# A change to a kernel

A Trainium2 kernel in Tile. Each change is traced through the code before it is run; then its result is given, and at the end why.

## The inputs

From the reference program:

~~~python
D_MODEL = 1024
BATCH = 1
SEQ = 512
DEPTH = 1
SSD_EXPAND = 2
SSD_D_INNER = SSD_EXPAND * D_MODEL
SSD_HEAD_DIM = 64
SSD_N_HEADS = SSD_D_INNER // SSD_HEAD_DIM
SSD_N_GROUPS = 4
SSD_D_STATE = 128
SSD_CONV = 4
SSD_CHUNK = 128
SSD_CONV_DIM = SSD_D_INNER + 2 * SSD_N_GROUPS * SSD_D_STATE
ATT_HEAD_DIM = 64
ATT_N_HEADS = D_MODEL // ATT_HEAD_DIM
ATT_N_KV = 4
ATT_WINDOW = 128
ATT_BLOCK = 128
ATT_SCALE = ATT_HEAD_DIM ** -0.5
ROPE_THETA = 500000.0
ROPE_DIM = ATT_HEAD_DIM // 4
MOE_N_GROUPS = 8
MOE_EXPERTS_PER_GROUP = 8
MOE_N_EXPERTS = MOE_N_GROUPS * MOE_EXPERTS_PER_GROUP
MOE_TOP_K = 2
MOE_D_FF = 256
MOE_BLOCK = 128
RMS_EPS = 1e-6
COL_Z = SSD_D_INNER
COL_XBC = SSD_CONV_DIM
COL_DT = SSD_N_HEADS
COL_Q = ATT_N_HEADS * ATT_HEAD_DIM
COL_K = ATT_N_KV * ATT_HEAD_DIM
COL_V = ATT_N_KV * ATT_HEAD_DIM
COL_GATE = D_MODEL
IN_COLS = COL_Z + COL_XBC + COL_DT + COL_Q + COL_K + COL_V + 2 * COL_GATE
DEPTH_2 = 2
N_META = 16
BLOCK_Q = 128
SB_HEADS = 16
EPS = 1e-6
def setup_inputs(seed=0):
    out = dict(first_inputs(seed))
    for name, value in second_inputs(seed + 1).items():
        if name != "x":
            out[name + "_2"] = value
    return out
def setup_inputs(seed=0):
    import zlib
    import numpy as np
    out = dict(_drawn_inputs(seed))
    spreads = {}
    factors = {'ssd_norm_g': 2.845,
     'q_norm_g': 8.0,
     'k_norm_g': 7.701,
     'sinks': 64.0,
     'b_router_group': 4.063,
     'b_router_expert': 4.328,
     'kv_norm_g_2': 2.823,
     'kv_k_norm_g_2': 6.59,
     'b_norm_g_2': 5.737,
     'b_q_norm_g_2': 5.703,
     'b_subln_g_2': 3.027}
    for name, (base, spread) in spreads.items():
        noise = np.random.default_rng([zlib.crc32(name.encode()), seed]).standard_normal(out[name].shape)
        drawn = base * np.exp(spread * noise) if base else spread * noise
        out[name] = __import__('jax').numpy.asarray(drawn.astype(out[name].dtype))
    for name, factor in factors.items():
        out[name] = (out[name] * factor).astype(out[name].dtype)
    return out
~~~

## The kernel

This version passes the check below. Parts that the changes do not touch are left out, as marked.

~~~python
import math
from contextlib import ExitStack, contextmanager
import numpy as np
import concourse.bass as bass
import concourse.tile as tile
from concourse import mybir
F32 = mybir.dt.float32
F32R = mybir.dt.float32r
BF16 = mybir.dt.bfloat16
I32 = mybir.dt.int32
AF = mybir.ActivationFunctionType
ALU = mybir.AluOpType
AX = mybir.AxisListType
# ... lines 14 to 18 left out
T2 = 528
EPS = 1e-6
NEG = -1.0e30
C_ID, C_TRI, C_SWA, C_DIFF, C_SBM, C_SBL, C_LT, C_IOTA = 0, 128, 256, 512, 640, 768, 896, 1024
# ... lines 23 to 55 left out
class K:
    def __init__(self, ctx, tc, I, O):
        self.ctx, self.tc, self.nc, self.I, self.O = ctx, tc, tc.nc, I, O
# ... lines 59 to 70 left out
        self.ident = self.c[:, C_ID:C_ID + 128]
# ... lines 72 to 80 left out
    NS, slot = 44, 516
    CAP, GE = 48, 5
    NRAW, NSPL = 3, 2
    mn = 0
    def S(self, dt=F32, name="s"):
        return self.act.tile([128, self.slot], dt, tag="s", bufs=self.NS, name=name)
# ... lines 87 to 90 left out
    def P(self, tag="m", bufs=6, name="pm"):
        return self.ps.tile([128, 512], F32, tag=tag, bufs=bufs, name=name)
    def pin(self, ins):
        return self.tc.keep_in_program_order(ins)
# ... lines 95 to 103 left out
    def PD(self):
        self.pd_n += 1
        if (0, self.pd_n % 3 == 0, self.pd_n % 4)[self.wide]:
            return self.P(name="pd")
        return self.P(tag="d", bufs=2, name="pd")
# ... lines 109 to 113 left out
    def load_split(self, src, w, K=8, g=None):
        *_, W = self.split_steps(self.load(src, w), w, K, g)
        return W
    def split_steps(self, raw, w, K=8, g=None):
# ... lines 118 to 130 left out
        self.units = units
# ... lines 132 to 152 left out
        W, p = self.unit
        for _ in p:
# ... lines 155 to 171 left out
    def mm3(self, out, ah, al, bh, bl, K=8, start=True, stop=True):
        for _ in self.mm3s(out, ah, al, bh, bl, K, K, start, stop):
            pass
    def mm3s(self, out, ah, al, bh, bl, K, step, start=True, stop=True):
# ... lines 176 to 183 left out
    def mm(self, *a, **kw):
        self.nc.tensor.matmul(*a, **kw)
    @contextmanager
    def in_order(self, *engines):
        nc, pin = self.nc, self.pin
# ... lines 189 to 200 left out
    def evac(self, out, in_, scale=None):
        self.evac_n += 1
        if not self.evac_n % 2:
            self.nc.scalar.activation(out, in_, AF.Copy, scale=1.0 if scale is None else scale)
        elif scale is None:
            self.nc.vector.tensor_copy(out, in_)
        else:
            self.nc.vector.tensor_scalar(out, in_, scale, None, op0=ALU.mult)
    def rsqrt(self, out, ss, scale, n, name="rs", rows=128):
        nc = self.nc
        w, bufs = (8, 4) if n <= 8 else (80, 2)
# ... lines 212 to 220 left out
        self.nc.gpsimd.dma_start(t, bass.AP(tensor=src.tensor, offset=src.offset, ap=[[0, 128], [1, w]]))
# ... lines 222 to 245 left out
        nc, tc, I = self.nc, self.tc, self.I
# ... lines 247 to 320 left out
        acc = [[None] * 2 for _ in range(4)]
# ... lines 322 to 348 left out
        for _ in self.ssd_out(3, self.last_norm, acc):
# ... lines 350 to 381 left out
        nc, sm, I = self.nc, self.sm, self.I
# ... lines 383 to 405 left out
        rows = slice(t * 128, (t + 1) * 128)
# ... lines 407 to 417 left out
    def h2_split(self, N, t0, t1):
        nc = self.nc
        for t in range(t0, t1):
            for h in N["h2"][t]:
                hi, lo = self.X("h2h"), self.X("h2l")
# ... lines 423 to 450 left out
        nc.vector.tensor_reduce(m, v, axis=AX.X, op=ALU.max)
        nc.vector.tensor_tensor(ix, v, bc(m), op=ALU.is_equal)
        nc.vector.scalar_tensor_tensor(ix, ix, -float(n), io, op0=ALU.mult, op1=ALU.add)
        nc.vector.tensor_reduce(f, ix, axis=AX.X, op=ALU.min)
        nc.vector.tensor_tensor(oh, ix, bc(f), op=ALU.is_equal)
        return m, oh, f
    def router(self):
        nc, pool, rt, CAP = self.nc, self.mt, self.rt, self.CAP
        lg = self.lg
        V = nc.vector
        T = lambda shape, name, dt=F32: rt.tile(shape, dt, name=name)
        K = lambda shape, name, dt=F32: pool.tile(shape, dt, name=name)
# ... lines 463 to 471 left out
        V.tensor_reduce(el, el4, axis=AX.X, op=ALU.add)
        v1, oh1, f1 = self.first_max(el, 8, "a")
        el2 = T([128, 4, 8], "el2")
        V.scalar_tensor_tensor(el2, oh1, NEG, el, op0=ALU.mult, op1=ALU.add)
        v2, oh2, f2 = self.first_max(el2, 8, "b")
        oh = T([128, 4, 8], "oh12")
        V.tensor_tensor(oh, oh1, oh2, op=ALU.add)
# ... lines 479 to 483 left out
        pp, pc = self.P(), self.P()
# ... lines 485 to 499 left out
        jk = lambda: self.mp.tile([128, 512], F32, tag="lo", bufs=2, name="jk").rearrange("p (k t e) -> p k t e", k=2, t=4)
# ... lines 501 to 506 left out
        eid, rank, slot = T([128, 8], "eid"), K([128, 8], "rank"), K([128, 8], "slot")
        self.slot_of = slot
# ... lines 509 to 513 left out
        V.tensor_scalar(slot, rank, float(CAP), 8192.0, op0=ALU.is_ge, op1=ALU.mult)
        V.tensor_tensor(eid, eid, rank, op=ALU.add)
        V.tensor_tensor(slot, slot, eid, op=ALU.add)
        slots = K([128, 8, 16], "slots")
        self.slots = [slots[:, 4 * k:4 * k + 4] for k in range(2)]
        V.scalar_tensor_tensor(slots, self.iota[:, 0:16].unsqueeze(1).to_broadcast([128, 8, 16]), -float(CAP * self.GE), bc(slot, 16, 8), op0=ALU.mult, op1=ALU.add)
        yield
        V = self.PV
# ... lines 522 to 531 left out
        pw = self.P()
        for i, (A, B) in enumerate(ab):
            self.pin(nc.tensor.matmul(pw[0:64 + CAP, 0:64], lhsT=A, rhs=B, start=i == 0, stop=i == 7))
        self.idx = K([64 + CAP, 64], "idx", I32)
# ... lines 536 to 543 left out
        V.tensor_reduce(pg, e, axis=AX.X, op=ALU.add)
        V.reciprocal(pg, pg)
        V.tensor_scalar(s, e2, 1.0, None, op0=ALU.add)
        V.reciprocal(s, s)
        gw = self.gw = [K([128, 4], "gw0"), K([128, 4], "gw1")]
        V.tensor_tensor(gw[0], s, pg, op=ALU.mult)
        V.tensor_tensor(gw[1], gw[0], e2, op=ALU.mult)
    def slot_rows(self, out, v, f):
        V = self.PV
        V.tensor_scalar(f, v, 0.0, 1.0e6, op0=ALU.is_equal, op1=ALU.mult)
        V.scalar_tensor_tensor(f, f, self.half[0:64 + self.CAP], v, op0=ALU.add, op1=ALU.add)
        V.tensor_copy(out, f)
    def moe(self):
        nc, tc, I, CAP = self.nc, self.tc, self.I, self.CAP
        V = nc.vector
        pool = tc.tile_pool
        with pool(name="mt", bufs=1) as self.mt, pool(name="mr", bufs=1) as self.mr, pool(name="mp", bufs=1) as self.mp:
            cs = self.mt.tile([128, NALL - NCONST], F32, name="iota")
            nc.sync.dma_start(cs, I["consts"][:, NCONST:])
# ... lines 563 to 568 stand in the diff
            self.xgs = [self.mp.tile([128, 8, GE, CAP], F32, tag="xg", bufs=2, name="xg") for _ in range(2)]
            self.sgs = [self.mp.tile([128, 256], F32, tag="sg", bufs=2, name="sg") for _ in range(2)]
            self.ys = [self.mp.tile([128, 512], F32, tag="ys", bufs=3, name="ys") for _ in range(3)]
            for x in self.sgs + self.ys:
# ... lines 573 to 590 left out
            for e in range(64):
# ... lines 592 to 616 left out
                if e == 1:
                    self.full = nc.values_load(self.mxi[0:1, 0:1], min_val=0, max_val=512,
# ... lines 619 to 625 stand in the diff
                    mt = self.mp.tile([16, 1024], F32, tag="perm", bufs=2, name="meta")
                    nc.sync.dma_start(mt, I["meta"])
                if e == 59:
# ... lines 629 to 631 left out
                    hT = [self.hp.tile([128, T2], F32, tag="h", bufs=8, name="hT") for _ in range(8)]
# ... lines 633 to 641 left out
                    x2 = [self.cb.tile([128, 2048], F32, name="x2a"), self.st_tile("wl")]
# ... lines 643 to 663 stand in the diff
                            for k in range(2):
                                V.scalar_tensor_tensor(x2[t][:, c], ys[t][:, 1024 * k + 512 * i:1024 * k + 512 * i + 512], self.gw[k][:, t:t + 1], x2[t][:, c],
# ... lines 666 to 675 left out
    def a_units(self):
        W = self.I["a_w_o"]
        return [(self.I["a_w_qkv"][i + hg], 2048, 8) for hg in range(4) for i in (0, 4, 8)] + [(W[u][:, :1280], 1280, 5) for u in range(4)] \
            + [(W[u][:, 1280:], 768, 3) for u in range(4)]
# ... lines 680 to 707 stand in the diff
        wd = [self.moe_raw(e + x, 2) for x in range(2)]
        for m in range(2):
            p = self.P()
            for f in range(2):
                for x in range(2):
                    self.pin(nc.tensor.matmul(p[64 * x:64 * x + 64, :], lhsT=hz[j][:, x, f], rhs=wd[x][:, 1024 * f + 512 * m:1024 * f + 512 * m + 512],
                                              start=f == 0, stop=f == 1))
            c = slice(512 * m, 512 * m + 512)
            self.split_to(self.ysp[j][:, 0, c], self.ysp[j][:, 1, c], p, self.last_w[:, j:j + 1])
# ... lines 717 to 733 left out
    def group(self, g):
        nc, CAP, GE = self.nc, self.CAP, self.GE
        V = self.PV
        perm = self.mp.tile([128, 4, 256], F32R, tag="perm", bufs=2, name="perm")
# ... lines 738 to 741 left out
        V = nc.vector
        xg = self.xgs[g % 2]
        def rows(k, p):
            p3 = p.rearrange("p (k c) -> p k c", k=2)[:, :, 0:CAP * GE]
            self.evac(xg[:, k:k + 2].rearrange("p k e c -> p k (e c)"), p3)
        if not g:
            for k0 in (0, 4):
                pp = [self.P() for _ in range(2)]
# ... lines 750 to 767 left out
    def overflow(self):
        nc, tc, I, CAP = self.nc, self.tc, self.I, self.CAP
        NB, NM = 1024 // CAP + 1, 511 // CAP + 1
        V = nc.vector
        pa, tab, ph, pq, py, po = [self.P() for _ in range(6)]
        w = self.mp.tile([128, 4, 256], F32R, tag="perm", bufs=2, name="ow").rearrange("p a b -> p (a b)").bitcast(F32)
        hid = self.mp.tile([128, 256], F32, tag="lo", bufs=2, name="ohid")[0:CAP]
        hT = self.mp.tile([128, 2 * CAP], F32, tag="hT", bufs=2, name="ohT")
        idx = self.c[:, C_IOTA:C_IOTA + 64]
        S = 64 + CAP
        with tc.If(self.full > CAP):
            with tc.tile_pool(name="ov", bufs=1, side="right") as ov:
                T = lambda shape, name, dt=F32: ov.tile(shape, dt, name=name)
# ... lines 781 to 803 left out
                for k in range(2):
                    m, bp, pp = T([128, 4], f"om{k}"), T([128, 4], f"obp{k}"), T([128, 4], f"opp{k}")
# ... lines 806 to 821 left out
                rows = T([S, NB], "orow", I32)
# ... lines 823 to 828 left out
                with tc.For_i(0, n, 1) as i:
                    ex = nc.values_load(ebi[0:1, bass.ds(i, 1)], engines=[ET.SP], min_val=0, max_val=63,
                                        skip_runtime_bounds_check_because="an expert's number")
                    rc = ov.tile([S, 1], I32, name="orc")
                    V.tensor_copy(rc, rows[:, bass.ds(i, 1)])
                    perm = [ov.tile([128, CAP], F32, tag="opm", bufs=4, name="opm") for _ in range(4)]
# ... lines 835 to 849 left out
                    for j in range(2):
                        for k in range(8):
                            if k % 4 == 0:
                                nc.sync.dma_start(w, I["w_moe"][bass.ds(ex, 1), j, :, 256 * k:256 * k + 1024].rearrange("o p c -> (o p) c"))
                            nc.tensor.matmul(ph[0:CAP, 256 * j:256 * j + 256], lhsT=xt[:, k * CAP:(k + 1) * CAP], rhs=w[:, k % 4 * 256:k % 4 * 256 + 256],
                                             start=k == 0, stop=k == 7)
                    nc.scalar.activation(hid, ph[0:CAP, 0:256], AF.Silu)
                    V.tensor_tensor(hid, hid, ph[0:CAP, 256:512], op=ALU.mult)
                    for f in range(2):
                        nc.tensor.transpose(pq[:, f * CAP:(f + 1) * CAP], hid[:, f * 128:(f + 1) * 128], self.ident[0:CAP, 0:CAP])
                    V.tensor_copy(hT, pq[:, :2 * CAP])
                    for f in range(2):
                        nc.sync.dma_start(w, I["w_moe"][bass.ds(ex, 1), 2, :, 1024 * f:1024 * f + 1024].rearrange("o p c -> (o p) c"))
                        for m in range(2):
                            nc.tensor.matmul(py[64 * m:64 * m + CAP, :], lhsT=hT[:, f * CAP:(f + 1) * CAP], rhs=w[:, 512 * m:512 * m + 512], start=f == 0, stop=f == 1)
# ... lines 865 to 873 stand in the diff
        return self.ring[self.mn % len(self.ring)] if self.mn < 171 else ("mr", self.NMP)
    def moe_load(self, n):
        for _ in range(n):
            e, j = self.morder.pop(0)
            raw = self.moe_tile()
            self.pin(self.nc.sync.dma_start(raw, self.I["w_moe"][e, j]))
# ... lines 880 to 884 left out
    def moe_raw(self, e, j):
        while (e, j) not in self.mw:
            self.moe_load(1)
        return self.mw.pop((e, j))
# ... lines 889 to 893 left out
    def expert_l(self, e, p):
        CAP = self.CAP
        sg = self.sgs[e % 2]
        lo = self.mp.tile([128, 256], F32, tag="lo", bufs=2, name="lo")[64:64 + CAP]
# ... lines 898 to 900 left out
    def expert_t(self, sg, hz=None):
        nc, CAP = self.nc, self.CAP
        pt = self.P()
        for f in range(2):
            self.pin(nc.tensor.transpose(pt[:, f * 128:f * 128 + 128], sg[:, f * 128:(f + 1) * 128], self.ident))
        if hz is not None:
            self.evac(hz[:, :, 0:CAP], pt[:, 0:256].rearrange("p (f c) -> p f c", f=2)[:, :, 0:CAP])
            return
        hT = self.mp.tile([128, 2 * CAP], F32, tag="hT", bufs=2, name="hT")
        self.evac(hT.rearrange("p (f c) -> p f c", f=2), pt[:, 0:256].rearrange("p (f c) -> p f c", f=2)[:, :, 0:CAP])
        return hT
    def expert_d(self, hT, e):
        nc, CAP = self.nc, self.CAP
        wd = self.moe_raw(e, 2)
        py = self.P()
        for f in range(2):
            for m in range(2):
                self.pin(nc.tensor.matmul(py[64 * m:64 * m + CAP, :], lhsT=hT[:, f * CAP:(f + 1) * CAP],
                                          rhs=wd[:, 1024 * f + 512 * m:1024 * f + 512 * m + 512], start=f == 0, stop=f == 1))
# ... lines 920 to 926 stand in the diff
        self.PV.tensor_copy(pf, posi)
# ... lines 928 to 984 left out
        at = self.S(name="acT")
# ... lines 986 to 990 left out
        V = nc.vector
# ... lines 992 to 1018 left out
        S = []
# ... lines 1020 to 1038 left out
    def swa_qk(self, dq, kd, kv, qc, kc, out):
        nc = self.nc
        V = nc.vector
# ... lines 1042 to 1047 left out
        ks, kl = [self.S(F32R, name=x)[:, :512] for x in ("ks", "kl")]
        self.split_to(ks, kl, p, kc)
        yield
        qs = []
        for j in (2 * kv, 2 * kv + 1):
            p = turn(lambda t: dq[t][j // 4][:, j % 4 * 128:(j % 4 + 1) * 128])
            for par in range(2):
                s = self.S(F32R, name="qs")[:, :512]
                a, o = slice(64 * par, 64 * par + 64), slice(64 - 64 * par, 128 - 64 * par)
                nc.scalar.activation(s[a], p[a], AF.Copy, scale=qc[a])
                V.scalar_tensor_tensor(s[o], p[a], qc[a], s[a].bitcast(F32), op0=ALU.mult, op1=ALU.subtract)
                qs.append(s)
            yield
        out += [ks, kl, qs]
    def swa_scores(self, S, kv, n, mask, snk):
# ... lines 1063 to 1065 left out
        x0 = max(n - 1, 0) * 128
        qs = slice(n * 128, (n + 1) * 128)
        ks, kl, qq = S
        pp = []
# ... lines 1070 to 1081 stand in the diff
        for par in range(2):
            s = self.S(name="sc")
            sv = s[:, :512].rearrange("p (i k) -> p i k", i=2)
            pv = pp[par].rearrange("p (i k) -> p i k", i=2)
            for i in range(2):
                nc.vector.tensor_tensor_reduce(sv[:, i, :nk], pv[:, i, :nk], mask[:, k0:], 1.0, NEG, op0=ALU.add, op1=ALU.max, accum_out=mx[:, par * 2 + i:par * 2 + i + 1])
# ... lines 1088 to 1093 left out
        nc.vector.tensor_tensor(es.rearrange("p (a i) -> p a i", a=2), sk, mx2, op=ALU.subtract)
        nc.vector.tensor_scalar(nm, mx, -1.0, None, op0=ALU.mult)
        nc.scalar.activation(es, es, AF.Exp)
        for par in range(2):
# ... lines 1098 to 1102 left out
        for par in range(2):
# ... lines 1104 to 1107 left out
    def swa_turn(self, kv, n, sc):
        nc = self.nc
        w = []
        for hf in range(2 if n else 1):
            pt = self.P()
            for j in range(4):
                par, i = j // 2, j % 2
# ... lines 1115 to 1118 left out
    def swa_values(self, dq, kv, n, w):
        nc = self.nc
        qs = slice(n * 128, (n + 1) * 128)
# ... lines 1122 to 1135 left out
    def dense_x(self, conv, u0, u1, W=()):
# ... lines 1137 to 1180 left out
    def dense_g(self):
        nc = self.nc
        gate_d = self.gate_d
        for which in range(2):
            for n in range(4):
                wh, wl = self.load_split(self.I["w_gate_in"][4 * which + n], 2048)
                for t in range(4):
                    ts = slice(t * 128, (t + 1) * 128)
# ... lines 1189 to 1195 left out
    def attn_out(self, ya):
# ... lines 1197 to 1209 left out
        for n in range(4):
            wh, wl = self.load_split(self.I["w_attn_out"][n], 2048)
            for t in range(4):
# ... lines 1213 to 1216 left out
                ts = slice(t * 128, (t + 1) * 128)
# ... lines 1218 to 1222 left out
    def ssd_out(self, g, st, acc):
        nc = self.nc
        yh, yl, rg = st["yh"], st["yl"], st["rg"]
        for n in range(2):
# ... lines 1227 to 1229 left out
            for t in range(4):
                ts = slice(t * 128, (t + 1) * 128)
# ... lines 1232 to 1251 left out
        V = self.PV
# ... lines 1253 to 1266 left out
        V = nc.vector
# ... lines 1268 to 1403 left out
        py = self.P()
# ... lines 1405 to 1446 left out
    def ssd_rms(self, st):
        nc, sm = self.nc, self.sm
        sq = st.pop("sq")
# ... lines 1450 to 1456 left out
    def block2(self, hT):
        pool = self.tc.tile_pool
        with pool(name="cp2", bufs=1) as self.cp, pool(name="sm2", bufs=1) as self.sm, \
                pool(name="actx", bufs=1) as self.actx, pool(name="act2", bufs=1) as self.act:
# ... lines 1461 to 1467 stand in the diff
        with self.tc.tile_pool(name="la", bufs=1) as self.la:
# ... lines 1469 to 1474 left out
    def norm_begin(self, g, d=None, cols=(0, T2)):
        return {"g": g, "d": d, "xs": ([], []), "acc": [None, None], "cols": slice(*cols)}
# ... lines 1477 to 1497 left out
    def norm_end(self, N, tiles, row=True):
        nc, sm = self.nc, self.sm
        V = nc.vector
        c = N["cols"]
        acc = N["acc"][0]
        V.tensor_tensor(acc[:, c], acc[:, c], N["acc"][1][:, c], op=ALU.add)
# ... lines 1504 to 1518 left out
        rc = sm.tile([128, 5], F32, tag="rmrc", bufs=2, name="rmrc")[:, :n]
# ... lines 1520 to 1541 left out
    def proj_tok(self, *a):
        for _ in self.proj_tok_s(*a):
            pass
# ... lines 1545 to 1549 left out
        for x, _ in enumerate(self.mm3s(p[0:b - a, :256], lambda k: xh[k][:, a:b], lambda k: xl[k][:, a:b], lambda k: wh[:, k], lambda k: wl[:, k], 8, 4)):
# ... lines 1551 to 1554 left out
    def layer_a(self, hT, g, g1):
        V = self.nc.vector
# ... lines 1557 to 1564 left out
        def late():
            r["k"], r["c"] = self.norm_end(N, self.KB)
# ... lines 1567 to 1572 stand in the diff
        heads = [(hg, j) for hg in range(4) for j in range(4)]
        with self.in_order("tensor"):
# ... lines 1575 to 1632 left out
        V = self.nc.vector
# ... lines 1634 to 1649 left out
    def qkv(self, hg, xs, r, out, late=None):
        for nm, base in (("q", 0), ("k", 4)):
            W = self.take()
            out[nm] = []
            for i in range(2):
                t = self.H8(nm + "T")
                out[nm].append(t)
                def done(s, p):
                    if r:
                        self.nc.vector.tensor_tensor(t[:, s[0]:s[1]], p, r[nm][:, s[0]:s[1]], op=ALU.mult)
                    else:
                        self.evac(t[:, s[0]:s[1]], p)
# ... lines 1662 to 1667 left out
        W = self.take()
        v = [self.S(F32R, name="v")[:, :512].rearrange("p (h x d) -> p x h d", h=4, x=2) for _ in self.KB]
        rc = r["c"]
        for b, tl in enumerate(self.KB):
            n = tl[1] - tl[0]
            def done(p):
                h, l = [v[b][0:n, x] for x in range(2)]
                self.split_to(h, l, p.rearrange("p (h d) -> p h d", h=4), rc[0:n, b:b + 1])
            self.proj_tok(W, xs, tl, done)
            self.tick()
# ... lines 1678 to 1691 stand in the diff
        yield
        nc.scalar.activation(ks[a], k[a], AF.Copy)
        nc.scalar.activation(ks[o], k[a], AF.Copy)
        nc.gpsimd.tensor_tensor(kl[a], k[a], ks[a].bitcast(F32), op=ALU.subtract)
    def zero_tail(self, i):
        if i == 0:
            w = [self.la.tile([128, 512], F32R, tag="w", bufs=2, name=x) for x in ("wzh", "wzl")]
# ... lines 1699 to 1703 left out
    def sb_steps(self, sets, heads, need, begin):
# ... lines 1705 to 1718 left out
        while s < 3 * len(heads) or any(x >= s for x in todo):
# ... lines 1720 to 1722 left out
            if t < len(heads):
# ... lines 1724 to 1734 left out
                if j == 0 and i == 1:
                    at(s, 0.5, self.sb_scores_last, S)
                    at(s + LW, 3, self.sb_weights, S, "last")
# ... lines 1738 to 1740 left out
            for _, _, f, a in sorted(todo.pop(s, []), key=lambda x: x[:2]):
# ... lines 1742 to 1746 left out
                next(more, None)
# ... lines 1748 to 1754 stand in the diff
        at = []
        for i in tiles:
# ... lines 1757 to 1763 stand in the diff
        z = self.S(name="zs")
# ... lines 1765 to 1767 left out
        self.evac(z[:, 0:x], p[:, 0:x])
        self.sb_soft(S, (j, tiles[0]), z, c, at)
    def sb_soft(self, S, key, z, n, at):
# ... lines 1771 to 1773 left out
        nc.vector.tensor_scalar(d[:, :n], z[:, :n], 40.0, 0.0, op0=ALU.subtract, op1=ALU.max)
# ... lines 1775 to 1779 left out
        z, t, d, n, at = S.pop(("z", key))
# ... lines 1781 to 1789 left out
        return bass.AP(tensor=x.tensor, offset=x.offset + s * (n - 1), ap=ap[:-1] + [[-s, n]])
# ... lines 1791 to 1804 left out
    def sb_turn(self, S, j, i):
        p = self.P()
        T = lambda c, w, k: self.nc.tensor.transpose(p[:, 128 * c:128 * c + 128], w[:, 128 * k:128 * k + 128], self.ident)
# ... lines 1808 to 1899 left out
    def mlp(self, hT, N, layer):
        nc, I = self.nc, self.I
        V = nc.vector
        last = layer == 1
# ... lines 1904 to 1910 left out
        for c in range(4):
            hid = ([], [])
            for u in range(4):
                W = self.load_split(I["mlp_w_in"][layer, 4 * c + u], 2048)
                for i in range(2):
# ... lines 1916 to 1919 left out
                    def done(s, p):
                        a, b = s[0] - off, s[1] - off
                        nc.scalar.activation(r[:, a:b], p, AF.Relu)
                        V.scalar_tensor_tensor(r[:, a:b], p, 0.0, r[:, a:b], op0=ALU.max, op1=ALU.mult)
# ... lines 1924 to 1926 left out
                if c == 0 and u == 1:
                    rb, rc = self.norm_end(N, tl, not last)
                    del N
                    if last:
                        V.tensor_tensor(rc, rc, rc, op=ALU.mult)
                    else:
# ... lines 1933 to 1935 left out
                        acc = [self.S(name="acc") for _ in range(8)]
                if last and c == 0 and u == 2:
                    acc = [[self.S(name="acc")[:, :512] for _ in range(2)] for _ in range(4)]
                    for t, (a, b) in enumerate(tl):
                        for i in range(2):
                            p = self.P()
                            for k in range(4):
                                nc.tensor.transpose(p[:, k * 128:(k + 1) * 128], hT[4 * i + k][:, a:b], self.ident)
                            self.evac(acc[t][i], p)
# ... lines 1945 to 1959 stand in the diff
                        d, h = acc[k], hT[k]
                        def done(s, p):
                            x = slice(*s)
                            if c == 0:
                                self.evac(d[:, x], p)
                            elif c < 3:
                                V.tensor_tensor(d[:, x], p, d[:, x], op=ALU.add)
                            else:
                                V.tensor_tensor(d[:, x], p, r2[:, x], op=ALU.mult)
                        for _ in self.proj_T(W, hid, i, spans, done):
# ... lines 1970 to 1979 left out
    def layer_b(self, N, bg, kvg, g1):
        nc, I = self.nc, self.I
        V = nc.vector
# ... lines 1983 to 2019 left out
        def need(g):
            while g in fills:
                self.rest([fills.pop(0)])
# ... lines 2023 to 2025 left out
            yield from self.out_proj(I["b_w_o"], 0, 4, oh, ol, ho, ((0, 256), (256, 512)), 16)
# ... lines 2027 to 2032 stand in the diff
            qk = {0: self.diff_split(qT[0], kT[0])}
            qT[0] = kT[0] = None
            yield 2
            def step():
                h, i, w = todo.pop(0)
# ... lines 2038 to 2042 left out
            def norm():
                if outs and next(outs[0], 1):
                    outs.pop(0)
                    if len(oh) == 4:
                        fills.append(out_early())
            for h in range(8):
                if h == 4:
                    need(names[2])
                if h not in qk:
                    qk[h] = self.diff_split(qT[h], kT[h])
                    qT[h] = kT[h] = None
                for i in range(4):
                    todo.append((h, i, self.diff_scores(h, i, *qk[h], lam)))
                    if i == 1 and h not in (3, 7):
                        qk[h + 1] = self.diff_split(qT[h + 1], kT[h + 1])
                        qT[h + 1] = kT[h + 1] = None
                    yield 1.5 if h < 4 else 0.6
                    norm()
# ... lines 2061 to 2066 stand in the diff
                norm()
            while outs:
# ... lines 2069 to 2074 left out
        N = self.norm_begin(g1, cols=(16, T2))
# ... lines 2076 to 2078 left out
    def v_tok(self, u, xs, r, vt, g):
        V = self.nc.vector
        rc = r["c"]
        W = self.load_split(self.I["kv_w"][4 + u], 2048, g=g)
        for b, tl in enumerate(self.XT):
# ... lines 2084 to 2086 left out
            def done(p):
                V.tensor_scalar(vt[b][u // 2][0:n, (u % 2) * 256:(u % 2) * 256 + 256], p, rc[0:n, b:b + 1], None, op0=ALU.mult)
            yield from self.proj_tok_s(W, xs, tl, done)
    def lam_cols(self):
        nc, sm, I = self.nc, self.sm, self.I
        V = nc.vector
# ... lines 2093 to 2098 left out
        V.tensor_reduce(s, pr, axis=AX.X, op=ALU.add)
# ... lines 2100 to 2102 left out
        V.tensor_scalar(lam, lam, init, None, op0=ALU.add)
# ... lines 2104 to 2106 left out
    def qk_proj(self, wsrc, half, xs, tiles, tk, g, prep, late=None):
        for b in tiles:
            tk.append(self.S(name="tk")[:, :512])
        tiles = list(tiles)
        for u in range(2):
            W = self.load_split(wsrc[2 * half + u], 2048, g=g)
            for b, tl in enumerate(tiles):
                n = tl[1] - tl[0]
                def done(p):
                    self.evac(tk[b][0:n, u * 256:u * 256 + 256], p)
# ... lines 2117 to 2121 left out
    def qk_prep(self, tk, tiles, half, r, gain, outT, rc0, shift):
        nc, sm = self.nc, self.sm
        V = nc.vector
# ... lines 2125 to 2132 left out
        for b, tl in enumerate(tiles):
# ... lines 2134 to 2140 left out
            V.tensor_reduce(ss, sq.rearrange("p (h d) -> p h d", d=64), axis=AX.X, op=ALU.add)
            rs = sm.tile([128, 8], F32, tag="qrs", bufs=4, name="drs")[0:n]
            self.rsqrt(rs, ss, r["c2"][0:n, x:x + 1], 8, rows=n)
# ... lines 2144 to 2149 left out
            turn(b)
            yield 1
# ... lines 2152 to 2166 stand in the diff
        L = 16 + 128 * (i + 1)
        spans = [(0, L)] if L <= 512 else [(0, 256), (256, L)]
# ... lines 2169 to 2173 left out
        dd = sm.tile([128, 2], F32, tag="ddd", bufs=3, name="ddd")
        ps = {}
# ... lines 2176 to 2185 stand in the diff
                    V.tensor_tensor(p[:, b - a - 128:b - a], p[:, b - a - 128:b - a], mask, op=ALU.add)
                V.tensor_reduce(mx[:, m, x:x + 1], p[:, :b - a], axis=AX.X, op=ALU.max)
        if ns == 2:
            V.tensor_reduce(nm, mx, axis=AX.X, op=ALU.max, negate=True)
# ... lines 2190 to 2192 left out
        for m in range(2):
            for x, (a, b) in enumerate(spans):
                nc.scalar.activation(pr[m][:, a:b], ps[m, x][:, :b - a], AF.Exp, bias=nm[:, m:m + 1], accum_out=ds[:, m, x:x + 1])
        if ns == 2:
            V.tensor_reduce(dd, ds, axis=AX.X, op=ALU.add)
# ... lines 2198 to 2204 left out
    def diff_T(self, h, i, w):
# ... lines 2206 to 2209 left out
        qs = slice(i * 128, (i + 1) * 128)
# ... lines 2211 to 2219 left out
        V = nc.vector
# ... lines 2221 to 2240 left out
        V.scalar_tensor_tensor(r, t, 1.5, r, op0=ALU.add, op1=ALU.mult)
# ... lines 2242 to 2249 left out
def units(w, width=256):
    K, N = w.shape
    return np.ascontiguousarray(
        w.reshape(K // 128, 128, N // width, width).transpose(2, 1, 0, 3)).reshape(N // width, 128, -1)
def layout(i):
# ... lines 2255 to 2298 left out
    a["a_w_qkv"] = units(f("a_w_qkv_2")[0])
    a["a_w_o"] = units(f("a_w_o_2")[0])
    a["kv_w"] = units(f("kv_w_2"))
    a["kv_k_g"] = f("kv_k_norm_g_2").reshape(128)
    a["b_w_q"] = units(f("b_w_q_2")[0])
    a["b_q_g"] = f("b_q_norm_g_2").reshape(128)
    a["b_lambda"] = f("b_lambda_2").reshape(256)
# ... lines 2306 to 2312 stand in the diff
        k = K(ctx, tc, I, O)
# ... lines 2314 to 2327 left out
~~~

## The check

Each version is built for the chip and then run in the instruction-level simulator with its race detector on. The run must end, and the outputs must be finite and agree with the reference within bounds. A version can fail by a data race, a semaphore race, a deadlock, NaN or inf, wrong values, a read of memory that it has not written, or a refusal by the build. The simulator fills memory that was never written with NaN and refuses most reads of bytes that still belong to an earlier tile. Tile gives a tile its slot at its first write; tiles of one tag take their slots in the order in which the code first writes them, while other ready work may be reordered; a deadlock over slots is found when the kernel is built.

## Change 1, to the kernel above

~~~diff
--- before.py
+++ after.py
@@ -563,6 +563,7 @@
             self.iota, self.slotc, self.half = cs[:, 0:256], cs[:, C_SLOT - NCONST:C_SLOT - NCONST + 128], cs[:, C_HALF - NCONST:C_HALF - NCONST + 1]
             self.lastc = cs[:, C_LAST - NCONST:C_LAST - NCONST + 256]
             self.moe_load(len(self.ring) - 3)
+            self.scattered = []
             self.y_d = self.dr.tile([2048, 512], F32, name="y_d")
             GE = self.GE
             NG = -(-64 // GE)
@@ -619,7 +620,7 @@
                                                skip_runtime_bounds_check_because="a token goes to an expert once at most")
                 if e == 2:
                     for j in range(60, 64):
-                        self.scatter(self.ys[2], self.idx[:, j:j + 1])
+                        self.scatter(self.ys[2], self.idx[:, j:j + 1], 1)
                 if e == 4:
                     self.overflow()
                 if e == 56:
@@ -643,21 +644,23 @@
                     x2 = [x2[t // 2][:, t % 2 * 1024:t % 2 * 1024 + 1024] for t in range(4)]
                     for t in range(4):
                         nc.sync.dma_start(x2[t], self.x2_d[t * 128:(t + 1) * 128])
+                if e == 57:
+                    self.last_rows()
                 if e == 60:
                     pm = self.P()
                     for k in range(8):
                         self.pin(nc.tensor.transpose(pm[:, k * 16:(k + 1) * 16], mt[:, k * 128:(k + 1) * 128], self.ident[0:16, 0:16]))
                     for k in range(8):
                         nc.scalar.activation(hT[k][:, 0:16], pm[:, k * 16:(k + 1) * 16], AF.Copy)
-                    self.last_rows()
                 if e == 61:
                     ys = []
                     for t in range(4):
                         ys.append(self.st_tile(("raw", "raw", "wh", "raw")[t]))
                         if t == 0:
                             self.ahead(self.a_units())
-                        nc.sync.dma_start(ys[t].rearrange("p (k c) -> p k c", k=2),
-                                          self.y_d.rearrange("(k t p h) c -> t p k (h c)", k=2, t=4, h=2)[t])
+                        y = nc.sync.dma_start(ys[t].rearrange("p (k c) -> p k c", k=2),
+                                              self.y_d.rearrange("(k t p h) c -> t p k (h c)", k=2, t=4, h=2)[t])
+                        self.after(y, self.scattered)
                     for t in range(4):
                         for i in range(2):
                             c = slice(512 * i, 512 * i + 512)
@@ -680,28 +683,19 @@
     def last_rows(self):
         nc = self.nc
         V = self.PV
-        Q = []
-        for k in range(2):
-            Q.append(self.mp.tile([128, 4, 256], F32, tag="perm", bufs=2, name="lastq"))
-            for t in range(4):
-                V.tensor_scalar(Q[k][:, t], self.lastc, self.slot_of[:, 4 * k + t:4 * k + t + 1], None, op0=ALU.is_equal)
-        pp = [self.P() for _ in range(2)]
-        pw = self.P()
-        for j in range(2):
-            c = slice(128 * j, 128 * j + 128)
-            for t in range(4):
-                for k in range(2):
-                    self.pin(nc.tensor.matmul(pp[j][:, 128 * t:128 * t + 128], lhsT=Q[k][:, t, c], rhs=self.ident, start=t == 0 and k == 0, stop=t == 3 and k == 1, skip_group_check=True))
-        for j in range(2):
-            c = slice(128 * j, 128 * j + 128)
-            for t in range(4):
-                for k in range(2):
-                    self.pin(nc.tensor.matmul(pw[:, j:j + 1], lhsT=Q[k][:, t, c], rhs=self.gw[k][:, t:t + 1], start=t == 0 and k == 0, stop=t == 3 and k == 1))
+        Q, Q1 = [self.mp.tile([128, 4, 256], F32, tag="perm", bufs=2, name="lastq") for _ in range(2)]
+        for t in range(4):
+            for k, x in enumerate((Q, Q1)):
+                V.tensor_scalar(x[:, t], self.lastc, self.slot_of[:, 4 * k + t:4 * k + t + 1], self.gw[k][:, t:t + 1], op0=ALU.is_equal, op1=ALU.mult)
+            V.tensor_tensor(Q[:, t], Q[:, t], Q1[:, t], op=ALU.add)
         self.last_w = self.mt.tile([128, 2], F32, name="lastw")
-        nc.vector.tensor_copy(self.last_w, pw[:, 0:2])
         self.last_p = self.mp.tile([128, 2, 512], F32R, tag="perm", bufs=2, name="lastp")
         for j in range(2):
-            self.evac(self.last_p[:, j], pp[j])
+            p = self.P()
+            for t in range(4):
+                self.pin(nc.tensor.transpose(p[:, 128 * t:128 * t + 128], Q[:, t, 128 * j:128 * j + 128], self.ident))
+            V.tensor_reduce(self.last_w[:, j:j + 1], p, axis=AX.X, op=ALU.add)
+            V.tensor_scalar(self.last_p[:, j], p, 0.0, None, op0=ALU.is_gt)
     def expert_pair(self, hz, j):
         nc = self.nc
         e = 60 + 2 * j
@@ -865,9 +859,18 @@
                     for m in range(2):
                         V.tensor_copy(y[64 * m:64 * m + CAP], py[64 * m:64 * m + CAP])
                     self.scatter(y, rc)
-    def scatter(self, y, rows):
-        self.nc.gpsimd.indirect_dma_start(out=self.y_d[:, :], out_offset=bass.IndirectOffsetOnAxis(ap=rows, axis=0), in_=y[0:64 + self.CAP], in_offset=None,
-                                          bounds_check=2047, oob_is_err=False)
+    def after(self, ins, others):
+        for x in others:
+            self.tc.add_manual_dep(ins.ins, x.ins.name, mybir.DependencyInfo(mybir.DependencyClass.Sync, mybir.DependencyReason.DATA), reason="rows")
+    def scatter(self, y, rows, free=0):
+        x = self.nc.gpsimd.indirect_dma_start(out=self.y_d[:, :], out_offset=bass.IndirectOffsetOnAxis(ap=rows, axis=0), in_=y[0:64 + self.CAP], in_offset=None,
+                                              bounds_check=2047, oob_is_err=False)
+        if free:
+            for o in self.scattered:
+                self.tc.declare_no_dep(x.ins, o.ins, reason="the rows of two blocks are disjoint")
+            if len(self.scattered) > 3:
+                self.after(x, [self.scattered.pop(0)])
+            self.scattered.append(x)
     NMP = 7
     ring = [("raw", 3)] * 3 + [("wh", 2), ("wl", 2)] * 2 + [("mr", NMP)] * NMP
     def next_ring(self):
@@ -920,7 +923,7 @@
         y = self.ys[e % 3]
         nc.scalar.activation(y[0:CAP], py[0:CAP], AF.Copy)
         nc.vector.tensor_copy(y[64:64 + CAP], py[64:64 + CAP])
-        self.scatter(y, self.idx[:, e:e + 1])
+        self.scatter(y, self.idx[:, e:e + 1], 1)
     def sincos(self, posi):
         nc, sm = self.nc, self.sm
         pf = sm.tile([128, 4], F32, name="posf")
@@ -1070,12 +1073,11 @@
         for par in range(2):
             p = self.P()
             pp.append(p)
-            a = slice(64 * par, 64 * par + 64)
             for i in range(2):
                 q = qq[2 * i + par]
                 o = p[:, i * 256:i * 256 + 256]
                 nc.tensor.matmul(o, lhsT=q[:, qs], rhs=ks[:, x0:x0 + 256], start=True, stop=False)
-                nc.tensor.matmul(o, lhsT=q[a, qs], rhs=kl[a, x0:x0 + 256], start=False, stop=True)
+                nc.tensor.matmul(o, lhsT=q[:, qs], rhs=kl[:, x0:x0 + 256], start=False, stop=True)
         sc = []
         mx = sm.tile([128, 4], F32, tag="mx", bufs=3, name="mx")
         sums = sm.tile([128, 4], F32, tag="sums", bufs=3, name="sums")
@@ -1461,7 +1463,7 @@
             self.NS, self.slot = 48 - self.NX, 528
             self.block2_body(hT)
     H = ((0, 256), (256, 528))
-    HX = ((16, 272), (272, 528))
+    HX = ((16, 528),)
     def block2_body(self, hT):
         nc, I = self.nc, self.I
         gcol = {n: self.small(I[n], [128, 8], n) for n in ("kv_norm_g", "b_norm_g", "mlp_g0", "mlp_g1")}
@@ -1567,6 +1569,7 @@
             r["q"] = self.S(name="rq")
             V.tensor_scalar(r["q"], r["k"], 0.125, None, op0=ALU.mult)
         sets = [{"late": False} for _ in range(4)]
+        self.klz = self.kl_tiles([self.la.tile([128, T2], F32R, tag="kl", bufs=2, name="klz") for _ in range(2)])
         self.rest([self.qkv(0, xs, r, sets[0], late)])
         del hT, N
         ho = {}
@@ -1678,14 +1681,16 @@
             if b == 4:
                 out["v"] = v
             yield 1
+    def kl_tiles(self, kl):
+        for i, t in enumerate(kl):
+            self.nc.gpsimd.memset(t[64 - 64 * (i % 2):128 - 64 * (i % 2)].bitcast(F32), 0.0)
+        return kl
     def sb_split(self, S, j):
         nc = self.nc
         a, o = slice(64 * (j % 2), 64 * (j % 2) + 64), slice(64 - 64 * (j % 2), 128 - 64 * (j % 2))
         q, k = S["q"][j // 2], S["k"][j // 2]
-        qs, ks = [self.la.tile([128, T2], F32R, tag="qk", bufs=7, name=x) for x in ("qs", "ks")]
-        if j % 2 == 0:
-            S["kl"] = self.la.tile([128, T2], F32R, tag="qk", bufs=7, name="kl")
-        kl = S["kl"]
+        qs, ks = [self.la.tile([128, T2], F32R, tag="qk", bufs=6, name=x) for x in ("qs", "ks")]
+        kl = self.klz[j % 2]
         S["qk", j] = qs, ks, kl
         nc.scalar.activation(qs[a], q[a], AF.Copy)
         nc.gpsimd.tensor_tensor(qs[o], q[a], qs[a].bitcast(F32), op=ALU.subtract)
@@ -1748,7 +1753,6 @@
             yield 1
             s += 1
     def sb_scores(self, S, j, tiles):
-        lo = 64 * (j % 2)
         qs, ks, kl = S["qk", j]
         p = self.P()
         c = 0
@@ -1757,7 +1761,7 @@
             n, m = 128 * (i + 1), max(128 * (i + 1), 256)
             q = slice(128 * i, 128 * i + 128)
             self.mm(p[:, c:c + m], lhsT=qs[:, q], rhs=ks[:, 0:m], start=True, stop=False)
-            self.mm(p[:, c:c + m], lhsT=qs[lo:lo + 64, q], rhs=kl[lo:lo + 64, 0:m], start=False, stop=True)
+            self.mm(p[:, c:c + m], lhsT=qs[:, q], rhs=kl[:, 0:m], start=False, stop=True)
             at.append((c, c + n))
             c += n
         x = 128 * tiles[-1] if len(tiles) == 1 else 128
@@ -1945,15 +1949,20 @@
             if c == 3:
                 del xs
             for u in range(4):
-                W = self.load_split(I["mlp_w_out"][layer, 4 * c + u], 2048)
+                W = self.load_split(I["mlp_w_out"][layer, 4 * c + u], 2048, 4 if last else 8)
                 if last:
+                    n, x = divmod(u, 2)
+                    if not x:
+                        out = [self.PD() for _ in range(4)]
                     for t in range(4):
-                        d = acc[t][u // 2][:, (u % 2) * 256:(u % 2) * 256 + 256]
-                        def done(p):
-                            V.scalar_tensor_tensor(d, p, rc[:, t:t + 1], d, op0=ALU.mult, op1=ALU.add)
-                        self.proj_tok(W, hid, (128 * t, 128 * t + 128), done)
-                        if c == 3 and u % 2:
-                            nc.sync.dma_start(self.O[128 * t:128 * t + 128, 512 * (u // 2):512 * (u // 2) + 512], acc[t][u // 2])
+                        ts = slice(128 * t, 128 * t + 128)
+                        self.mm3(out[t], lambda k: hid[0][4 * x + k][:, ts], lambda k: hid[1][4 * x + k][:, ts], lambda k: W[0][:, k], lambda k: W[1][:, k],
+                                 K=4, start=not x, stop=x == 1)
+                        if x:
+                            d = acc[t][n]
+                            V.scalar_tensor_tensor(d, out[t], rc[:, t:t + 1], d, op0=ALU.mult, op1=ALU.add)
+                            if c == 3:
+                                nc.sync.dma_start(self.O[128 * t:128 * t + 128, 512 * n:512 * n + 512], d)
                 else:
                     for i in range(2):
                         k = 2 * u + i
@@ -2027,6 +2036,7 @@
         def attn():
             todo, outs = [], []
             spare = []
+            self.klz = self.kl_tiles([self.S(F32R, name="klz") for _ in range(4)])
             for _ in range(1):
                 raw = self.st.tile([128, 2112], F32R, tag="raw", bufs=self.NRAW, name="ohl").rearrange("p (a c) -> p a c", a=4)[:, :, :512]
                 spare += [(raw[:, 2 * i], raw[:, 2 * i + 1]) for i in range(2)]
@@ -2061,6 +2071,7 @@
                     if len(todo) > 3:
                         step()
                 del qk[h]
+            self.klz = None
             while todo:
                 step()
                 yield 1.5
@@ -2152,15 +2163,17 @@
     def diff_split(self, q, k):
         nc = self.nc
         qs, ks = [[self.S(F32R, name=x) for _ in range(2)] for x in ("dqs", "dks")]
-        kl = self.S(F32R, name="dkl")
+        self.kln += 2
+        kl = self.klz[self.kln % 4:self.kln % 4 + 2]
         for m in range(2):
             a, o = slice(64 * m, 64 * m + 64), slice(64 - 64 * m, 128 - 64 * m)
             nc.scalar.activation(qs[m][a, :512], q[a], AF.Copy)
             nc.gpsimd.tensor_tensor(qs[m][o, :512], q[a], qs[m][a, :512].bitcast(F32), op=ALU.subtract)
             nc.scalar.activation(ks[m][a], k[a], AF.Copy)
             nc.scalar.activation(ks[m][o], k[a], AF.Copy)
-            nc.gpsimd.tensor_tensor(kl[a], k[a], ks[m][a].bitcast(F32), op=ALU.subtract)
+            nc.gpsimd.tensor_tensor(kl[m][a], k[a], ks[m][a].bitcast(F32), op=ALU.subtract)
         return qs, ks, kl
+    kln = 0
     def diff_scores(self, h, i, qs, ks, kl, lam):
         nc, sm = self.nc, self.sm
         V = nc.vector
@@ -2176,10 +2189,9 @@
         for x, (a, b) in enumerate(spans):
             e = max(b, a + 256)
             for m in range(2):
-                lo = 64 * m
                 p = ps[m, x] = self.P()
                 self.mm(p[:, :e - a], lhsT=qs[m][:, i * 128:(i + 1) * 128], rhs=ks[m][:, a:e], start=True, stop=False)
-                self.mm(p[:, :e - a], lhsT=qs[m][lo:lo + 64, i * 128:(i + 1) * 128], rhs=kl[lo:lo + 64, a:e], start=False, stop=True)
+                self.mm(p[:, :e - a], lhsT=qs[m][:, i * 128:(i + 1) * 128], rhs=kl[m][:, a:e], start=False, stop=True)
             for m in range(2):
                 p = ps[m, x]
                 if b == L:
@@ -2306,7 +2318,9 @@
     a["b_subln_g"] = f("b_subln_g_2").reshape(128, 1)
     a["b_w_o"] = units(f("b_w_o_2")[0])
     a["mlp_w_in"] = np.stack([units(f("mlp_w_in_2")[j]) for j in range(2)])
-    a["mlp_w_out"] = np.stack([np.concatenate([units(f("mlp_w_out_2")[j, 1024 * c:1024 * c + 1024]) for c in range(4)]) for j in range(2)])
+    wo = f("mlp_w_out_2")
+    a["mlp_w_out"] = np.stack([np.concatenate([units(wo[0, 1024 * c:1024 * c + 1024]) for c in range(4)]),
+                               np.stack([units(wo[1, 1024 * c + 512 * x:1024 * c + 512 * x + 512], 512)[n] for c in range(4) for n in range(2) for x in range(2)])])
     return a
 def build(nc, I, O):
     with tile.TileContext(nc, schedule_with_timeline_sim=True) as tc, ExitStack() as ctx:
~~~

### Trace

1. Hunks, in order.
 - `moe`: adds the list `self.scattered`.
 - e == 2 scatter: now `free=1`.
 - `last_rows()` moves from e == 60 to e == 57. The `y_d` load gains manual deps on the scatters left in the list.
 - `last_rows`: `Q`, `Q1` and `last_p` in tag "perm" (bufs=2); transposes replace matmuls.
 - `scatter`/`after`: no-dep declarations and Sync deps.
 - expert scatter: `free=1`.
 - `swa_scores`: the second matmul uses 128 rows.
 - `HX`: one span of 512.
 - `layer_a`, `kl_tiles`, `sb_split`, `sb_scores`: `klz` with zeroed halves, tag "kl" 2 slots, "qk" 7 to 6.
 - last `mlp`: 512-wide units, four open PSUM tiles.
 - `attn`, `diff_split`, `diff_scores`: four `klz` tiles of tag "s".
 - `layout`: layer 1 of `mlp_w_out` regrouped.

2. Scatter ordering. Does every scatter reach the `y_d` load? Four scatters run at e == 2, plus those of the experts. With four in the list, a fifth makes `self.after(x, [self.scattered.pop(0)])` wait for the oldest, then appends itself. Scatter n therefore waits for n-4, and the last four cover all four residue chains. The load at e == 61 calls `self.after(y, self.scattered)` on those four, so earlier ones are covered transitively. The overflow scatter keeps `free=0` and its ordinary tracking. The list is created before the loop, so it exists when first used. Disjoint rows rest on slot arithmetic in omitted lines; out-of-range rows are dropped by `bounds_check=2047`. No fault is visible here.

3. `last_rows` arithmetic. `Q[:, t]` becomes (lastc == slot_k0)·gw0, `Q1` likewise for k=1, and their sum goes into `Q`. Each transpose puts 128 columns at `p[:, 128 * t:...]`, four per 512-column bank. Reducing a row gives the weight of that slot, and `is_gt` 0 gives the permutation. `gw` is a product of reciprocals of positive sums and an exponential-like factor, so the mask is right for a filled slot. Operands are SBUF or one PSUM input; legal for VectorE. `last_w` is read later by `expert_pair`. Values are sound.

4. Slots of "perm" around the move. Who holds the two slots at e == 57? The tag is written by the group tiles `perm`, by `ow` at e == 4, then at e == 56 by:
 `mt = self.mp.tile([16, 1024], F32, tag="perm", bufs=2, name="meta")`
 `nc.sync.dma_start(mt, I["meta"])`.
 This gives `meta` one slot, call it A. Its readers are at e == 60: `self.pin(nc.tensor.transpose(pm[...], mt[:, k * 128:(k + 1) * 128], ...))`. So A is held until those eight transposes are done.

5. Allocation at e == 57. The t=0, k=0 `tensor_scalar` writes `Q` first and takes slot B once the group tile there is released. The t=0, k=1 `tensor_scalar` writes `Q1` first and needs a third slot; only A and B exist.
 - Can B be freed? `Q` is still read by `V.tensor_tensor(Q[:, t], Q[:, t], Q1[:, t], op=ALU.add)`, which needs `Q1`, and by the transposes after it. It cannot.
 - Can A be freed? Only after the e == 60 transposes of `mt`.

6. Can the e == 60 transposes run ahead of `last_rows`? Both sets are on TensorE and both go through `self.pin`, which is `keep_in_program_order`. The e == 57 transposes read `Q[:, t, ...]`, hence depend on the add and on `Q1`. Pinned order puts them before the e == 60 transposes. The chain is: `Q1` first write needs slot A; slot A needs the `mt` transposes; these follow the `Q` transposes; these need `Q1`. That is a cycle on every schedule. Before the change, `mt` was read first at e == 60 and `last_rows()` came after, so A was free in time.

7. Could another allocation order break the cycle? Tiles of one tag are first written in code order, so `meta` at e == 56 precedes `Q` and `Q1` at e == 57. Were a group tile also written between them, it would only hold a slot as well. Lines 629 to 631 and 633 to 641 are left out, but the printed read of `mt` stands at e == 60 whatever they hold. The cycle remains.

8. `swa_scores`. `s[a]` holds high q and `s[o]` low q, while `ks` multiplies all rows, so `kl` is the low part of the same doubled k. The full-row product adds low·low only. Closed.

9. `sb_split`. `kl_tiles` zeroes 64..127 of tile 0 and 0..63 of tile 1; head j writes rows `a` of `klz[j % 2]`, the other half. Each `klz` write for j+2 must be traced after the scores of j; those schedule lines of `sb_steps` are left out, so this stays open. Space grows by 8·2112 − 7·2112 = 2112 bytes; the total cannot be formed.

10. `diff_split`. `kln` goes 2, 4, 6, so slices are `klz[2:4]`, `klz[0:2]`, `klz[2:4]`; parity matches `m`. Head h+2 is split at i == 1 of head h+1 or, for head 4, at its own start, after all four scores of h. The values hold. Tag "s" holds four tiles through attention against two `dkl` before; the peak is not printable.

11. Last `mlp`. u = 2n + x matches the `layout` order c, n, x; `units(..., 512)` gives 4·512 = 2048 columns, so K=4 fits. `hid[0][4 * x + k]` runs over 0..7. Group x=0 opens and x=1 closes in one bank per t. Four `PD` tiles are alive; with `wide` at 2, three go to "m" and one to "d", but the value of `wide` is in omitted lines. `HX` (16, 528) is 512 columns, exactly one bank.

12. Weighing. Steps 9 to 11 leave possibilities that depend on unseen lines. Steps 4 to 7 give a slot cycle that holds on every schedule: three live tiles in a two-slot tag, with the only release behind pinned transposes. Such a cycle is found when the kernel is built, before any value is computed. The forecast is a deadlock over the "perm" slots.

Verdict before the run: it deadlocks (chance of passing: 4 in 100).

### Result

The version deadlocked.

~~~text
DeadlockException: Deadlock detected!
Tile lastq_11676 (needed by I-11678, InstTensorScalarPtr from kernel.py::101) is waiting for a slot of tag 'perm' of pool 'mp' (bufs=2); all of that tag's slots are held by meta_11615, perm_11265.
If the tiles on a line above must be live at the same time, raise bufs= for their tag or give some of them another tag.
  line 2339, in kernel: build(nc, aps, out)
  line 2326, in build: with tile.TileContext(nc, schedule_with_timeline_sim=True) as tc, ExitStack() as ctx:
~~~

## Trying a fix

The message has `lastq_11676`, for I-11678, waiting while `meta_11615` and `perm_11265` hold both "perm" slots. The two `lastq` tiles are created together before the first `tensor_scalar`, so the numbers suggest that `Q` itself waits. Step 5 supposed a slot free for `Q` and blamed `Q1`; its other holder, `meta`, is right. `mt` is read by the transposes at e == 60. `perm_11265` is likely the last group's tile: `GE` = 5 puts experts 60 to 63 in group 12, probably still gathered after e == 57. The call at e == 57 set it off: pinned transposes of `Q` precede those later readers. With `meta` first written at e == 56 and two slots in the tag, a repair needs both slots free, so the call must follow the transposes of `mt`; delaying `meta` alone would leave only one slot.

~~~diff
--- before.py
+++ after.py
@@ -645,6 +645,4 @@
                     for t in range(4):
                         nc.sync.dma_start(x2[t], self.x2_d[t * 128:(t + 1) * 128])
-                if e == 57:
-                    self.last_rows()
                 if e == 60:
                     pm = self.P()
@@ -653,4 +651,5 @@
                     for k in range(8):
                         nc.scalar.activation(hT[k][:, 0:16], pm[:, k * 16:(k + 1) * 16], AF.Copy)
+                    self.last_rows()
                 if e == 61:
                     ys = []
~~~

At e == 60 the `mt` transposes are traced before `last_rows`, as in the passing kernel, where two `lastq` tiles fitted. `Q1` ends with the fourth add, and `last_p` can take its slot while `Q` is still transposed. No tile is added, and the new routine needs fewer PSUM tiles than the old one. The remaining risk is a hidden second fault: the reuse of `klz`, the space totals, or `self.PV` reading PSUM, whose definition is left out. Chance of passing: 72 in 100.

The patched version passed the check.

The run confirms that calling `last_rows` after the transposes of `mt` cures the fault; the patched version was not run on a chip. It gives up the early placement at e == 57 and keeps the rewritten routine. The try says that the call must follow the transposes of `mt`; that holds only while the tag keeps two slots and the same tiles. The message names two other repairs, more slots or another tag for some of the tiles, and neither was tried. That `perm_11265` belongs to group 12 and is read after e == 57 is a guess at left-out lines, as is the remark that delaying `meta` alone leaves one slot. No other hunk was tested alone.

## Why change 1 failed

The deciding rule is that a tile takes a slot of its tag at its first write and keeps it until its last use is done. Where an engine's instructions are all pinned they keep program order, so a reader traced later on that engine cannot run early to free a slot.

Before the change these lines were protected by their place: the transposes of `mt` stood ahead of the call to `last_rows`, so nothing that `last_rows` first wrote had to precede the release of `meta`. The other holder in the message, `perm_11265`, must likewise have uses that the early call put behind `last_rows`, but those lines are left out.

On a chip. The build stops while the instructions are being ordered, so no program exists and nothing reaches a chip.

The trace in hindsight. Steps 4 and 6 decided it: `meta` keeps one slot until e == 60, and pinned order puts its readers behind `last_rows`.

Step 5 is false where it says that `Q` "takes slot B once the group tile there is released". The message lists no lastq tile among the holders, so the build stopped before any lastq had a slot. The cycle of step 6 through `Q1` would be met only after that. Step 12 is false where it counts three live tiles and one release: the group tile `perm_11265` was live too, so both slots were held before `Q` and `Q1` asked for theirs.

Steps 9 and 11 left doubts resting on left-out lines, and step 10 an unformed space peak. The patched version keeps all those changes and passed, so the check found no fault there. Step 3's account of `gw` and step 8's doubled k rest on left-out lines.

To carry over. When a call is moved earlier past the readers of another tile of its tag, list every tile of that tag live at the new place, and check that what the call first writes finds slots that are free or are released by uses that need not wait for the call, given that instructions cannot pass each other on an engine where all of them are pinned.
